# A change to a kernel

A Trainium2 kernel in Tile. Each change is traced through the code before it is run; then its result is given, and at the end why.

## The inputs

From the reference program:

~~~python
D_MODEL = 1024
BATCH = 1
SEQ = 512
DEPTH = 1
CTX_LEN = 256
GRID_W = 64
N_ATTN_HEADS = 16
QK_NOPE_DIM = 64
QK_ROPE_DIM = 32
V_HEAD_DIM = 64
Q_LORA_RANK = 384
KV_LORA_RANK = 256
ROPE_THETA = 10000.0
Q_BLOCK = 128
ATTN_SCALE = (QK_NOPE_DIM + QK_ROPE_DIM) ** -0.5
N_SSD_HEADS = 16
SSD_HEAD_DIM = 64
SSD_GROUPS = 2
HEADS_PER_GROUP = N_SSD_HEADS // SSD_GROUPS
SSD_STATE = 128
SSD_CONV = 5
SSD_CHUNK = 128
D_INNER = N_SSD_HEADS * SSD_HEAD_DIM
GN = SSD_GROUPS * SSD_STATE
XBC_WIDTH = D_INNER + 2 * GN
ATTN_WIDTH = N_ATTN_HEADS * V_HEAD_DIM
MIX_WIDTH = ATTN_WIDTH + D_INNER
D_FF = 2816
FFN_CONV = 3
N_MOD = 6
EPS = 1e-6
IN_SPLITS = (Q_LORA_RANK, KV_LORA_RANK, QK_ROPE_DIM, D_INNER, XBC_WIDTH, 2 * N_SSD_HEADS)
IN_WIDTH = sum(IN_SPLITS)
IN_OFFSETS = tuple(int(o) for o in np.cumsum(IN_SPLITS)[:-1])
kernel_name = "hybrid_mla_ssd_diffusion_layer"
~~~

The reference program's inputs, by name, type and shape:

~~~text
x: float32 [1, 512, 1024]
c: float32 [1, 1024]
ctx: float32 [1, 256, 1024]
c_ctx: float32 [1024]
w_mod: float32 [1, 1024, 6144]
b_mod: float32 [1, 6144]
mix_pre_norm: float32 [1, 1024]
mix_post_norm: float32 [1, 1024]
w_in: float32 [1, 1024, 3264]
q_norm: float32 [1, 384]
w_q_up: float32 [1, 384, 1536]
kv_norm: float32 [1, 256]
w_kv_up: float32 [1, 256, 2048]
ssd_conv_w: float32 [1, 5, 1536]
ssd_conv_b: float32 [1, 1536]
ssd_a_log: float32 [1, 2, 16]
ssd_dt_bias: float32 [1, 2, 16]
ssd_d: float32 [1, 16]
ssd_norm: float32 [1, 1024]
w_out: float32 [1, 2048, 1024]
ffn_pre_norm: float32 [1, 1024]
ffn_post_norm: float32 [1, 1024]
w_up: float32 [1, 1024, 5632]
ffn_conv_w: float32 [1, 3, 2816]
ffn_conv_b: float32 [1, 2816]
w_down: float32 [1, 2816, 1024]
~~~

## The kernel

This version passes the check below. Parts that the changes do not touch are left out, as marked.

~~~python
import collections
import heapq
import math
from contextlib import ExitStack
import numpy as np
import concourse.bass as bass
import concourse.tile as tile
from concourse import mybir
F32 = mybir.dt.float32
F32R = mybir.dt.float32r
AF = mybir.ActivationFunctionType
ALU = mybir.AluOpType
AX = mybir.AxisListType
PSUM = bass.MemoryType.PSUM
P = 128
D = 1024
S = 512
CT = 256
T = S + CT
KD = D // P
NH = 16
NPAIR = NH // 2
NKT = T // P
NX = S // P
DFF = 2816
NF = DFF // P
# ... lines 27 to 33 stand in the diff
               ("cw", 60), ("cb", 12), ("ssdn", 8), ("fw", 66), ("fb", 22),
               ("bmod", 48)):
    PRM[_n] = (_o, _w)
    _o += _w
# ... lines 38 to 45 stand in the diff
def constants():
    c = np.zeros((P, NCST), np.float32)
    def put(name, a):
        o, w = CST[name]
        c[: a.shape[0], o : o + w] = a
    i = np.arange(P)
# ... lines 52 to 76 stand in the diff
IDLE = 22, 13, 13
class Memory:
    def __init__(self, pool, plan=None):
        self.pool, self.plan, self.pieces, self.blocks = pool, plan, [], {}
    def get(self, at, shape, dt=F32):
        n = int(np.prod(shape[1:]))
        i = len(self.pieces)
        if self.plan is None:
            v = self.pool.tile([P, n], dt, name=f"piece{i}", tag=f"piece{i}", bufs=1)[: shape[0], :]
        else:
            (b, o), new = divmod(self.plan[i][0], 4), self.plan[i][1]
            if new:
                self.blocks[b] = self.pool.tile([P, 1024], dt, name=f"block{b}_{i}", tag=f"block{b}", bufs=1)
            v = self.blocks[b][: shape[0], o * 256 : o * 256 + n]
        self.pieces.append((v.tensor.name, (-(-n // 256), dt == F32), at))
        names = "abcde"[: len(shape) - 1]
        if len(shape) > 2:
            v = v.rearrange("p (" + " ".join(names) + ") -> p " + " ".join(names), **dict(zip(names, shape[1:])))
        return v
class Banks:
# ... lines 97 to 103 left out
    def get(self, kind):
        assert self.free[kind], f"no {kind} left"
        o, w = self.free[kind].pop(0)
        v = self.all[:, o : o + w]
        self.held[id(v)] = (v, kind, (o, w))
        return v
    def put(self, *aps):
        for ap in aps:
            _, kind, ow = self.held.pop(id(ap))
            self.free[kind].append(ow)
ENGINES = ("PE", "DVE", "Activation", "Pool", "SP")
# ... lines 115 to 123 left out
def price(x):
# ... lines 125 to 128 left out
    kind = type(x).__name__
    if "DMA" in kind:
# ... lines 131 to 136 left out
    if "Memset" in kind:
# ... lines 138 to 142 left out
    if "Reciprocal" in kind:
        return 69 + 6.25 * n
    if "TensorScalar" in kind and chip and sum(size(o) > 1 for o in ops[1:]) < 2:
# ... lines 146 to 170 left out
def dependences(ins, slots):
# ... lines 172 to 174 left out
    for i, x in enumerate(ins):
        e = engine_of(x)
        for w, l in ((False, x.ins), (True, x.outs)):
            for v in l:
# ... lines 179 to 184 left out
                row = math.prod(b.tensor.shape[1:]) if isinstance(b.tensor, tile.Tile) else 1 << 40
# ... lines 186 to 208 left out
class Graph:
    def __init__(self, preds, eng, dma, cost, share, tables, urgent, opens, shared):
        self.preds, self.eng, self.dma, self.cost, self.share, self.shared = preds, eng, dma, cost, share, shared
        self.tables, self.urgent, self.opens = tables, urgent, opens
# ... lines 213 to 217 left out
        self.before, c = [], 0.0
# ... lines 219 to 229 left out
        g.back, g.tables, g.urgent, g.opens = True, [None] * len(self.preds), (), ()
# ... lines 231 to 247 left out
    def schedule(self, rank, look=0.06):
# ... lines 249 to 251 left out
        later, now = {e: [] for e in ENGINES}, {e: [] for e in ENGINES}
# ... lines 253 to 262 left out
        for _ in range(n):
            while True:
                at = []
# ... lines 266 to 307 left out
def plan(ins, pieces, hints, units, rounds=16):
# ... lines 309 to 313 left out
    cost, share, tables = [price(x) for x in ins], [rows_used(x) for x in ins], [table(x) for x in ins]
    for (a0, a1), (b0, b1) in pins:
        before = [i for i in range(a0, a1) if eng[i] == "PE"][-2:]
# ... lines 317 to 330 left out
        inst, before = [((), -1e9)] * (units // 4), [((), -1e9)] * (units // 4)
        full, places = [set(p) for p in preds], []
        for t, (n, type_), at in pieces:
# ... lines 334 to 381 left out
def build(nc, tc, ctx, a, out, dbg=None, places=None):
    mm = nc.tensor.matmul
    act = nc.scalar.activation
    V, G = nc.vector, nc.gpsimd
    cp = ctx.enter_context(tc.tile_pool(name="cp", bufs=1))
    sl = Memory(ctx.enter_context(tc.tile_pool(name="sl", bufs=1)), places)
    bk = Banks(ctx.enter_context(tc.tile_pool(name="pp", bufs=1, space=PSUM)))
# ... lines 389 to 391 left out
    def c_(shape, name, dt=F32):
        return cp.tile(list(shape), dt, name=name, tag=name, bufs=1)
    def t4(*shape, dt=F32):
        return sl.get(here(), shape or (P, 1024), dt)
    def t2(*shape, dt=F32):
        return sl.get(here(), shape or (P, 512), dt)
    pget, pfree = bk.get, bk.put
    def load(dst, src, q=None):
        (q or nc.sync).dma_start(out=dst, in_=src)
# ... lines 401 to 405 left out
        (lo_eng or V).tensor_tensor(out=lo, in0=src, in1=hi, op=ALU.subtract)
# ... lines 407 to 420 left out
        V.tensor_scalar(out=yt.bitcast(I32), in0=x.bitcast(I32), scalar1=1, scalar2=None, op0=ALU.logical_shift_right)
        V.tensor_scalar(out=x, in0=x, scalar1=-0.5, scalar2=None, op0=ALU.mult)
        V.tensor_scalar(out=yt.bitcast(I32), in0=yt.bitcast(I32), scalar1=-1, scalar2=0x5F3759DF, op0=ALU.mult, op1=ALU.add)
# ... lines 424 to 451 left out
    tables = [(0, cst)]
    def C(name, lo=0, hi=None):
        o, w = CST[name]
        t = next(t for t in reversed(tables) if t[0] <= o)
        return t[1][:, o - t[0] + lo : o - t[0] + (w if hi is None else hi)]
# ... lines 457 to 459 left out
    ident = C("id")
    sel = c_([P, 32], "sel", F32R)
    V.tensor_copy(sel, C("sel"))
# ... lines 463 to 473 left out
        V.scalar_tensor_tensor(out=junk, in0=wt, scalar=0.5, in1=vec, op0=ALU.mult, op1=ALU.mult, accum_out=acc)
    def moddots(k, w0, w1, pm):
        for n, w in enumerate((w0, w1)):
            began = here()
            at = BLOCKS.index(k) - 3 + n
# ... lines 479 to 485 left out
    def token_scale(blocks, n, firsts, kind):
# ... lines 487 to 502 left out
        V.tensor_scalar(out=ss, in0=pS[:, :nt], scalar1=1.0 / D, scalar2=EPS, op0=ALU.mult, op1=ALU.add)
        pfree(pS)
        pr = pget(kind)
# ... lines 506 to 514 left out
        V.scalar_tensor_tensor(out=aa[:, k : k + 1], in0=md[:, 8 + k : 9 + k], scalar=1.0, in1=R("mixpre", k),
                               op0=ALU.add, op1=ALU.mult)
# ... lines 517 to 523 left out
        V.scalar_tensor_tensor(out=lo, in0=xt, scalar=b_, in1=hi, op0=ALU.add, op1=ALU.subtract)
# ... lines 525 to 529 left out
    V.scalar_tensor_tensor(out=cv, in0=th, scalar=1.0, in1=cv, op0=ALU.add, op1=ALU.mult)
    split(cvp[:16], cvp[32:48], cv)
    act(cch, cc, AF.Tanh, scale=0.5)
    V.scalar_tensor_tensor(out=cc, in0=cch, scalar=1.0, in1=cc, op0=ALU.add, op1=ALU.mult)
    V.tensor_scalar(out=cc, in0=cc, scalar1=0.5, scalar2=None, op0=ALU.mult)
    rB, pr, summed, rows = token_scale([xt[k // 2][:, k % 2, :] for k in range(KD)], S, {0: V, 2: V, 4: V, 6: V}, "b")
# ... lines 536 to 554 left out
    def half_of_z(nh, po, wz, k, i):
        for hp, wp in ((0, 0), (0, 1), (1, 0)):
            mm(po[i], lhsT=hx[k][:, hp, i * P : (i + 1) * P], rhs=wz[wp], start=(k == 0 and wp == 0 and hp == 0),
               stop=(k == KD - 1 and hp == 1))
# ... lines 559 to 561 left out
        V.scalar_tensor_tensor(out=zi, in0=zi, scalar=1.0, in1=po[i], op0=ALU.add, op1=ALU.mult)
    kept, products, pmod = {}, {}, pget("m")
    hx.extend([None] * KD)
    for k in BLOCKS:
# ... lines 566 to 574 left out
        modulated(k, xt[k // 2][:, k % 2, :], rB, pr, mod, sx, hx[k][:, 0, :], hx[k][:, 1, :])
        wz = weight(a["wz"][k][:, :512], 512)
        urgent.append(((mark, here()),))
        if k == 0:
            za = [pget("a"), pget("a")]
# ... lines 580 to 588 left out
    pfree(*za, pmod)
    spread(1, csc)
    zb = [pget("b"), pget("b"), pget("s"), pget("m")]
    mark = here()
    wz = [weight(a["wz"][k][:, 512:], 512) for k in range(KD)]
    urgent.append(((mark, here()),))
# ... lines 595 to 601 left out
    pfree(*zb)
    ctt = [t4(P, 4, CT) for _ in range(2)]
    for i in range(2):
        load(ctt[i], a["ct"][:, 4 * i : 4 * i + 4, :])
    rC, pr, *_ = token_scale([ctt[i // 2][:, i % 2 * 2 : i % 2 * 2 + 2, :] for i in range(4)], CT, {0: V}, "a")
    hcp = [t4(P, 2, 2, CT, dt=F32R) for _ in range(4)]
    for k in range(KD):
# ... lines 609 to 611 left out
        modulated(k, ctt[k // 4][:, k % 4, :], rC, pr, modc, scx, hcp[k // 2][:, k % 2, 0, :], hcp[k // 2][:, k % 2, 1, :])
    bk.cut(a=[two(0), two(2)], b=[bank(4), bank(5)], s=[bank(6), bank(7)], m=[])
    def gemm_T(wf, nk, cols, parts=((0, 0), (0, 1), (1, 0))):
        for k in range(nk):
            for pt in parts:
                for po, xf in cols:
                    mm(po, lhsT=wf(k, pt[0]), rhs=xf(k, pt[1]), start=(k == 0 and pt == parts[0]),
                       stop=(k == nk - 1 and pt == parts[-1]))
    hxv = lambda k, p_: hx[k][:, p_, :]
    hcv = lambda k, p_: hcp[k // 2][:, k % 2, p_, :]
# ... lines 622 to 635 stand in the diff
    xs, bn, bct = [None] * 2, [None] * 2, [None] * 2
    def xbc(m):
        w = weight(a["wxbc"][m])
        g = (m % 8) // 4 if m < 8 else m % 2
        pm = pget("a")
        gemm_T(blk(w), KD, both(pm) if m < 10 else ((pm[:, :S], hxv),))
        st = t4(P, T)
        for o, n in ((0, S), (S, CT))[: 2 if m < 10 else 1]:
            act(st[:, o : o + n], pm[:, o : o + n], AF.Identity, scale=cwh[:, m * 5 + 2 : m * 5 + 3], bias=cbh[:, m : m + 1])
# ... lines 645 to 649 left out
        pfree(pm)
        th = t4(P, T)
        n = T if m < 10 else S
# ... lines 653 to 657 left out
        V.scalar_tensor_tensor(out=st, in0=th, scalar=1.0, in1=st, op0=ALU.add, op1=ALU.mult)
        tx, tc_ = pget("b"), pget("b")
        for c in range(NKT):
            o = (c if c < NX else c - NX) * P
            nc.tensor.transpose((tx if c < NX else tc_)[:, o : o + P], st[:, c * P : (c + 1) * P], ident)
        if m < 8:
# ... lines 664 to 666 left out
            for i in range(3):
                src = tx[:, i * 256 : i * 256 + 256] if i < 2 else tc_[:, :256]
                act(xs[g][i][:, :, o : o + P], src.rearrange("p (c n) -> p c n", c=2), AF.Copy)
        else:
            bn[g] = t4(P, NKT, P, dt=F32R), t4(P, NKT, P, dt=F32R)
            act(bct[g][:, 0, :], st[:, :S], AF.Copy)
            for src, o, n in ((tx, 0, NX), (tc_[:, :CT], NX, 2)):
                split(bn[g][0][:, o : o + n], bn[g][1][:, o : o + n], src.rearrange("p (c n) -> p c n", c=n))
        pfree(tx, tc_)
    def latent(wn, nm, width, nrm, extra):
        rawt = []
        for m in range(nm):
            w = weight(a[wn][m])
            pm = pget("a")
            gemm_T(blk(w), KD, both(pm) if width == T else ((pm[:, :S], hxv),))
            rawt.append(t4(P, T) if width == T else t2())
            act(rawt[m], pm[:, :width], AF.Copy)
            pfree(pm)
            yield 8 if width == T else 5
        n_, nt = nm * P, width // P
        ssum = None
        for m in range(nm):
            sq = t4(P, T) if width == T else t2()
# ... lines 690 to 692 left out
            else:
                G.tensor_tensor(out=ssum, in0=ssum, in1=sq, op=ALU.add)
        pS = pget("b")
        for i in range(nt):
            mm(pS[:, i : i + 1], lhsT=ssum[:, i * P : (i + 1) * P], rhs=ones[:, :1], start=True, stop=True)
        ss = small(f"ss{nt}", nt)
        V.tensor_scalar(out=ss, in0=pS[:, :nt], scalar1=n_ * EPS, scalar2=None, op0=ALU.add)
        pfree(pS)
        rb = pget("a")
# ... lines 702 to 704 left out
        V.tensor_scalar(out=g, in0=R(nrm, 0, nm), scalar1=math.sqrt(n_) * extra, scalar2=None, op0=ALU.mult)
# ... lines 706 to 724 left out
    dsk, dtb, alog = hd_[:, :16], hd_[:, 16:48], hd_[:, 48:]
    raw = t2()
    load(raw, a["wkd"])
    wkd = t4(P, KD, 2, 64, dt=F32R)
    split(wkd[:, :, 0, :], wkd[:, :, 1, :], raw.rearrange("p (k m) -> p k m", k=KD))
    pm = pget("a")
    gemm_T(lambda k, p_: wkd[:, k, :, :].rearrange("p s m -> p (s m)"), KD, both(pm), parts=((0, 0), (0, 1)))
    kdl, kd = t4(64, T), t4(64, T)
    act(kdl, pm[64:128, :T], AF.Copy)
    V.tensor_tensor(out=kd, in0=pm[:64, :T], in1=kdl, op=ALU.add)
    pfree(pm)
    for m in (8, 0, 1, 2, 3):
        xbc(m)
    xsc = lambda g, c: xs[g][c // 2][:, c % 2, :]
    pr = pget("b")
    mm(pr[:64, :S], lhsT=C("rot")[:64, :64], rhs=kd[:, :S], start=True, stop=True)
    kc, ks = t2(64, S), t2(64, S)
    V.tensor_tensor(out=kc[32:64], in0=kd[32:64, :S], in1=C("cos")[32:64], op=ALU.mult)
    V.tensor_tensor(out=ks[32:64], in0=pr[32:64, :S], in1=C("sin")[32:64], op=ALU.mult)
    pfree(pr)
    V.tensor_tensor(out=kd[32:64, :S], in0=kc[32:64], in1=ks[32:64], op=ALU.add)
    krx, krc = t4(96, 2, S, dt=F32R), t2(96, 2, CT, dt=F32R)
    for t in (krx, krc):
        G.memset(t[64:96].bitcast(F32), 0.0)
    split(krx[32:64, 0, :], krx[32:64, 1, :], kd[32:64, :S])
    split(krc[32:64, 0, :], krc[32:64, 1, :], kd[32:64, S:])
    tp = pget("b")
    for c in range(NKT):
        nc.tensor.transpose(tp[:, c * 32 : (c + 1) * 32], kd[:32, c * P : (c + 1) * P], ident[:32, :32])
    chunked = lambda t, o, n: t[:, o : o + n * 32].rearrange("p (c h) -> p c h", h=32)
    every = lambda t, n=32: t[:, :n].unsqueeze(1).to_broadcast([P, NKT, n])
    soft = t4(P, 960)
    sv, se, su, sl_, sm = (chunked(soft, 192 * n, NKT) for n in range(5))
    V.tensor_tensor(out=sv, in0=tp[:, :192].rearrange("p (c h) -> p c h", h=32), in1=every(dtb), op=ALU.add)
    pfree(tp)
    V.scalar_tensor_tensor(out=se, in0=sv, scalar=-1.0, in1=sv, op0=ALU.mult, op1=ALU.max)
    act(se, se, AF.Exp, scale=-1.0)
    V.tensor_scalar(out=su, in0=se, scalar1=1.0, scalar2=None, op0=ALU.add)
    act(sl_, su, AF.Ln)
    V.tensor_scalar(out=su, in0=su, scalar1=-1.0, scalar2=None, op0=ALU.add)
    V.tensor_scalar(out=sm, in0=su, scalar1=0.0, scalar2=None, op0=ALU.is_equal)
    V.tensor_tensor(out=sl_, in0=sl_, in1=sm, op=ALU.add)
    V.tensor_tensor(out=su, in0=su, in1=sm, op=ALU.add)
    V.reciprocal(out=su, in_=su)
    V.tensor_tensor(out=sl_, in0=sl_, in1=su, op=ALU.mult)
    V.tensor_tensor(out=sl_, in0=sl_, in1=se, op=ALU.mult)
    V.scalar_tensor_tensor(out=sl_, in0=sv, scalar=0.0, in1=sl_, op0=ALU.max, op1=ALU.add)
    V.tensor_scalar(out=sl_, in0=sl_, scalar1=1e-37, scalar2=None, op0=ALU.max)
    ssd5, ssd3 = t4(P, 960), t2()
    aF, aB, lnd, cum, nb = (chunked(ssd5, 192 * n, NKT) for n in range(5))
    sw, Dt, E = chunked(ssd3, 0, NKT), chunked(ssd3, 192, NKT), chunked(ssd3, 384, NX)
    G.memset(aF, 0.0)
    G.memset(aB, 0.0)
    act(alog, alog, AF.Exp)
    for t, o in ((aF, 0), (aB, 16)):
        V.scalar_tensor_tensor(out=t[:, :, o : o + 16], in0=sl_[:, :, o : o + 16], scalar=-1.0,
                               in1=every(alog[:, o:], 16), op0=ALU.mult, op1=ALU.mult)
    act(lnd, sl_, AF.Ln)
    fl = lambda t: t.rearrange("p c h -> p (c h)")
    pc, pt_ = pget("s"), pget("s")
    mm(pc[:, :192], lhsT=C("trif"), rhs=fl(aF), start=True, stop=False)
    mm(pc[:, :192], lhsT=C("trib"), rhs=fl(aB), start=False, stop=True)
    mm(pt_[:, :192], lhsT=ones, rhs=fl(aF), start=True, stop=False)
    mm(pt_[:, :192], lhsT=ones, rhs=fl(aB), start=False, stop=True)
    V.tensor_copy(fl(cum), pc[:, :192])
    V.tensor_tensor(out=nb, in0=lnd, in1=cum, op=ALU.subtract)
    V.tensor_tensor(out=fl(sw), in0=pt_[:, :192], in1=fl(nb), op=ALU.add)
    act(fl(sw), fl(sw), AF.Exp)
# ... lines 793 to 807 stand in the diff
            if m == 6:
                yield from latent("wckv", 2, T, "kvn", 1.0)
            xbc(m)
            yield 8 if m < 10 else 5
    def bc(ap, n):
# ... lines 813 to 818 stand in the diff
        BT, CTt = bct[g][:, 0, :], bct[g][:, 1, :]
# ... lines 820 to 832 stand in the diff
        state = [None, None]
        for n in range(6):
            for dir_ in range(2):
                c = steps[dir_][n]
                if n >= 2:
                    entering[dir_][c] = state[dir_]
                if n == 5:
                    continue
                new, xw = t2(), t2()
                G.tensor_tensor(out=h8(xw), in0=h8(xsc(g, c)), in1=bc(hd(sw, c, dir_), 64), op=ALU.mult)
                xwp = t2(P, 512, dt=F32R), t2(P, 512, dt=F32R)
                split(*xwp, xw, V)
                pS = pget("s")
                for part, (i, j) in enumerate(((0, 0), (1, 0), (0, 1))):
                    mm(pS, lhsT=bn[g][i][:, c, :], rhs=xwp[j], start=part == 0, stop=part == 2)
                if n == 0:
                    act(new, pS, AF.Copy)
                else:
                    G.tensor_tensor(out=h8(new), in0=h8(state[dir_]), in1=bc(hd(Dt, c, dir_), 64), op=ALU.mult)
                    V.tensor_tensor(out=new, in0=pS, in1=new, op=ALU.add)
                pfree(pS)
                state[dir_] = new
                yield 2.5
        for cp2 in range(2):
# ... lines 857 to 883 stand in the diff
                    split(*ep, entering[dir_][c], V)
                    for part, (i, j_) in enumerate(((0, 0), (1, 0), (0, 1))):
                        mm(pO, lhsT=cp_[:, i, c * P : (c + 1) * P], rhs=ep[j_], start=part == 0, stop=part == 2)
                    to = t2()
                    V.tensor_tensor(out=h8(to), in0=h8(pO), in1=bc(hd(E, c, dir_), 64), op=ALU.mult)
                    pfree(pO)
                    G.tensor_tensor(out=ya, in0=ya, in1=to, op=ALU.add)
                yield 3
                yd = pget("s")
                for e in range(8):
                    mm(yd[:, e * 64 : e * 64 + 64], lhsT=M[e // 4][:, e % 4, j * P : (j + 1) * P],
                       rhs=xsc(g, c)[:, e * 64 : e * 64 + 64], start=True, stop=True)
                V.tensor_tensor(out=ya, in0=yd, in1=ya, op=ALU.add)
                pfree(yd)
                G.tensor_tensor(out=y[c][:, gs], in0=y[c][:, gs], in1=ya, op=ALU.mult)
                act(ya, y[c][:, gs], AF.Square, accum_out=ysq[:, g * NX + c : g * NX + c + 1])
                yield 2.5
    yT = []
    def ssd_finish():
        for c in range(NX):
            V.scalar_tensor_tensor(out=ysq[:, c : c + 1], in0=ysq[:, c : c + 1], scalar=4 * D * EPS,
                                   in1=ysq[:, NX + c : NX + c + 1], op0=ALU.add, op1=ALU.add)
            r = rsqrt(ysq[:, c : c + 1], 1)
            V.tensor_scalar(out=r, in0=r, scalar1=math.sqrt(D), scalar2=None, op0=ALU.mult)
            if c % 2:
                act(y[c], y[c], AF.Copy, scale=r)
# ... lines 910 to 912 left out
        for k in range(KD):
            tp = pget("s")
            for c in range(NX):
                nc.tensor.transpose(tp[:, c * P : (c + 1) * P], y[c][:, k * P : (k + 1) * P], ident)
            if k % 2 == 0:
                yT.append(t4(P, 2, S))
            act(yT[k // 2][:, k % 2, :], tp, AF.Copy, scale=R("ssdn", k))
            pfree(tp)
# ... lines 921 to 926 left out
    r32 = lambda ap: ap.bitcast(F32)
    vN, rope, ready = {}, {}, {}
    def project(hp):
        if hp % 4 == 0:
            vN[hp // 4] = vn = [t4(P, 2, 512) for _ in range(3)]
            wv = [weight(a["wv"][hp // 4, k], 512) for k in range(2)]
            for i in range(NKT):
                pm = pget("p")
                for k in range(2):
                    for xp, wp in ((0, 0), (0, 1), (1, 0)):
                        mm(pm, lhsT=kvt(k, xp, i), rhs=wv[k][wp], start=(k == 0 and wp == 0 and xp == 0),
                           stop=(k == 1 and xp == 1))
                act(vn[i // 2][:, i % 2, :], pm, AF.Copy)
                pfree(pm)
                yield 1.3
        if hp % 2 == 0:
            wr_ = weight(a["wqr"][hp // 2], 384)
            pq = pget("p")
# ... lines 945 to 955 stand in the diff
            split(qrs[:, 0, :], qrs[:, 1, :], qr)
            yield 3
        qrs = rope[hp // 2]
        wq = weight(a["wqn"][hp], 384)
        qt = [t4(P, 2, S, dt=F32R) for _ in range(2)]
        kx = [t4(P, 2, S, dt=F32R) for _ in range(2)]
        kcj = [t2(P, 2, CT, dt=F32R) for _ in range(2)]
        pq = pget("p")
        gemm_T(blk(wq), 3, ((pq, cqv),))
        split(qt[0][:, 0, :], qt[0][:, 1, :], pq)
        pfree(pq)
        wk = weight(a["wk"][hp], 256)
        yield 2
        pk = pget("p")
        gemm_T(blk(wk), 2, ((pk, lambda k, p_: kvx[k][:, p_, :]),))
        split(kx[0][:, 0, :], kx[0][:, 1, :], pk)
        pfree(pk)
        pk = pget("p")
        gemm_T(blk(wk), 2, ((pk[:, :CT], lambda k, p_: kvc[0][:, k, p_, :]),))
        split(kcj[0][:, 0, :], kcj[0][:, 1, :], pk[:, :CT])
        pfree(pk)
# ... lines 977 to 984 stand in the diff
        vsx, vsc = t4(P, NX, 4, 64, dt=F32R), t2(P, 2, 4, 64, dt=F32R)
        for i in range(3):
            dst = vsx[:, 2 * i : 2 * i + 2] if i < 2 else vsc
            vin = vN[hp // 4][i][:, :, (hp % 4) * P : (hp % 4 + 1) * P].rearrange("p c (s d) -> p c s d", s=2)
            act(dst[:, :, 0:4:3, :], vin, AF.Copy)
            G.tensor_tensor(out=dst[:, :, 1:3, :], in0=vin, in1=dst[:, :, 0:4:3, :], op=ALU.subtract)
        ready[hp] = list(zip(qt, kx, kcj)), (vsx, vsc)
        yield 2.5
    def scores(qkk, qi):
        q_, kx_, kc_ = qkk
        sc = pget("sc")
        ox, oc = (0, S) if bk.held[id(sc)][2][0] % 512 == 0 else (CT, 0)
        for part, (x_, y_) in enumerate(((0, 0), (0, 1), (1, 0))):
            for o, n, kk in ((ox, S, kx_), (oc, CT, kc_)):
                mm(sc[:, o : o + n], lhsT=q_[:, x_, qi * P : (qi + 1) * P], rhs=kk[:, y_, :], start=part == 0, stop=part == 2)
        nm, sm_ = small("nm"), small("rs")
        V.reduce_max(nm, sc[:, :T], axis=AX.X, negate=True)
        pe = t4(P, T)
        act(pe, sc[:, :T], AF.Exp, bias=nm, scale=1.0, accum_out=sm_)
        pfree(sc)
        V.reciprocal(out=sm_, in_=sm_)
        G.tensor_tensor(out=pe, in0=pe, in1=sm_.to_broadcast([P, T]), op=ALU.mult)
        return pe, ox, oc
    def transposed(pe, ox, oc, pT, q2):
        pTh, pTl, pTc = pT
        qs_ = slice(q2 * P, (q2 + 1) * P)
        tx, tc_ = pget("t"), pget("t")
        for c in range(NKT):
            o = (c if c < NX else c - NX) * P
            s_ = (ox if c < NX else oc) + o
            nc.tensor.transpose((tx if c < NX else tc_)[:, o : o + P], pe[:, s_ : s_ + P], ident)
# ... lines 1016 to 1018 left out
        pfree(tx, tc_)
    def weighted(po, pT, vs, j, half):
        vst = lambda c: (vs[0][:, c] if c < NX else vs[1][:, c - NX])[:, 2 * j : 2 * j + 2, :].rearrange("p s d -> p (s d)")
        for part in range(2):
            for c in range(NKT):
                rhs = pT[part][:, c, :] if c < NX else pT[2][:, part, c - NX, :]
                mm(po[:, half * 256 : half * 256 + 256], lhsT=vst(c), rhs=rhs, start=(part == 0 and c == 0),
                   stop=(part == 1 and c == NKT - 1))
    def pair_of_heads(hp, ahead):
        if hp not in ready:
            yield from project(hp)
        heads, vs = ready.pop(hp)
        if hp % 2 == 0:
            attn.append(t4(P, 2, S))
        at = attn[hp // 2][:, hp % 2, :]
        for j in range(2):
            if j == 1 and ahead:
                yield from project(hp + 1)
            po = pget("o")
# ... lines 1038 to 1044 left out
            lo_, hi_ = (slice(64, 128), slice(0, 64)) if j == 0 else (slice(0, 64), slice(64, 128))
            ol = t2()
            act(ol[hi_], po[lo_], AF.Copy)
            V.tensor_tensor(out=at[hi_], in0=po[hi_], in1=ol[hi_], op=ALU.add)
            pfree(po)
# ... lines 1050 to 1053 left out
    def projections():
# ... lines 1055 to 1058 left out
        for hp in range(NPAIR):
            yield from pair_of_heads(hp, hp < NPAIR - 1 and alone[0])
# ... lines 1061 to 1065 left out
    bk.free["t"].append(bank(7))
    run(second)
    for hp in range(NPAIR):
        dump(f"attn{hp}", attn[hp // 2][:, hp % 2, :])
    bk.cut(sc=[], o=[], t=[], p=[], a=[two(0), two(2), two(4), two(6)])
    held = nc.dram_tensor("held_rows", (NX, P, D), F32, kind="Internal").ap()
    scratch = nc.dram_tensor("mod_rows", (4, 8, P), F32, kind="Internal").ap()
    def modblock(src, j):
        wt = modcolumn(src * 8 + j)
        moddot(wt, cs, mod[:, src * 8 + j : src * 8 + j + 1])
    def modfinish(n, src, add, nrm, row=True):
        ms = mod[:, src * 8 : src * 8 + 8]
        V.tensor_tensor(out=ms, in0=ms, in1=R("bmod", src * 8, 8), op=ALU.add)
        if nrm is not None:
            V.tensor_scalar(out=ms, in0=ms, scalar1=add, scalar2=math.sqrt(D), op0=ALU.add, op1=ALU.mult)
            V.tensor_tensor(out=ms, in0=ms, in1=R(nrm, 0, 8), op=ALU.mult)
# ... lines 1082 to 1090 stand in the diff
        def one(k, i, w, l, halves=range(2)):
            for lp, wp in ((0, 0), (0, 1), (1, 0)):
                for nh in halves:
                    mm(po[i][:, nh * 512 : nh * 512 + 512], lhsT=l[lp][:, i * P : (i + 1) * P],
                       rhs=w[wp][:, nh * 512 : nh * 512 + 512], start=(k == 0 and lp == 0 and wp == 0),
                       stop=(k == nk - 1 and lp == 1))
        tail = []
        for k in range(nk):
            w, l = wf(k), lf(k)
# ... lines 1100 to 1103 left out
            else:
                tail.append((k, w, l))
        at = []
        for i in range(NX):
            at.append(len(nc.cur_bb.bb.instructions))
            cut = here()
            for halves in (range(2),) if i < NX - 1 else ((0,), (1,)):
                if halves == (1,):
                    pins.append(((cut, here()), (here(), here() + 3 * len(tail))))
                for k, w, l in tail:
                    one(k, i, w, l, halves)
            at[-1] = at[-1], len(nc.cur_bb.bb.instructions)
            done(i, po[i])
            pfree(po[i])
        pins.extend(zip(at, at[1:]))
    def parts(src, apart=True):
        if apart:
            hi, lo = t2(dt=F32R), t2(dt=F32R)
# ... lines 1122 to 1132 left out
    def sumsq(src, cuts):
        c0, n = [], len(cuts)
        for h in cuts:
            c0.append(small("sq0"))
            w = h.stop - h.start
            junk = t4() if w == 1024 else t2()
            act(junk, src[:, h], AF.Square, accum_out=c0[-1])
        if n == 1:
            V.tensor_scalar(out=c0[0], in0=c0[0], scalar1=D * EPS, scalar2=None, op0=ALU.add)
        else:
            V.tensor_scalar(out=c0[0], in0=c0[0], scalar1=c0[1], scalar2=D * EPS, op0=ALU.add, op1=ALU.add)
        return rsqrt(c0[0], 1)
    cuts_of = lambda i: (slice(0, 512), slice(512, 1024)) if i == NX - 1 else (slice(0, 1024),)
    def times_row(to, po, row, cuts):
        for j, h in enumerate(cuts):
            if not j:
                V.tensor_tensor(out=to[:, h], in0=po[:, h], in1=row[:, h], op=ALU.mult)
            else:
                act(to[:, h], po[:, h], AF.Copy)
                G.tensor_tensor(out=to[:, h], in0=to[:, h], in1=row[:, h], op=ALU.mult)
    def after_mix(i, po):
# ... lines 1154 to 1156 left out
        load(xr, a["xn"][:, i, :])
# ... lines 1158 to 1186 left out
        for n, (src, add, nrm) in enumerate(((2, 0.0, "mixpost"), (4, 1.0, "ffnpre"), (3, None, None))):
# ... lines 1188 to 1199 left out
        V.scalar_tensor_tensor(out=cv[:, 1:], in0=gate[:, : S - 1], scalar=R("fw", j * 3), in1=cv[:, 1:], op0=ALU.mult,
                               op1=ALU.add)
        V.scalar_tensor_tensor(out=cv[:, : S - 1], in0=gate[:, 1:S], scalar=R("fw", j * 3 + 2), in1=cv[:, : S - 1],
                               op0=ALU.mult, op1=ALU.add)
        act(cv, cv, AF.Gelu)
        V.tensor_tensor(out=cv, in0=other, in1=cv, op=ALU.mult)
# ... lines 1206 to 1217 left out
    for j, (pu, ws) in enumerate(begun):
        up(j, pu, ws, 256, 512)
        gated(j, pu[:, :S], pu[:, S:], (pu,))
    for j in range(EARLY, NF):
# ... lines 1222 to 1225 left out
        pu = pget("a")
# ... lines 1227 to 1232 left out
    def last(i, n):
# ... lines 1234 to 1236 left out
        V.tensor_scalar(out=ss[:, n - 1 : n], in0=ss[:, n - 1 : n], scalar1=ss[:, 0:1], scalar2=D * EPS,
# ... lines 1238 to 1240 left out
        load(xr, held[i])
        for h in (slice(0, 512), slice(512, 1024)):
            V.scalar_tensor_tensor(out=res[i][:, h], in0=res[i][:, h], scalar=c0, in1=xr[:, h], op0=ALU.mult, op1=ALU.add)
            load(out[i * P : (i + 1) * P, h], res[i][:, h])
    lefts = {}
    for half in range(2):
        c0_ = half * 512
        po = [pget("a") for _ in range(NX)]
        def products(k, i, w, l):
            for lp, wp in ((0, 0), (0, 1), (1, 0)):
                mm(po[i], lhsT=l[lp][:, i * P : (i + 1) * P], rhs=w[wp], start=(k == 0 and lp == 0 and wp == 0),
                   stop=(k == NF - 1 and lp == 1))
        tail = []
        for k in range(NF):
# ... lines 1255 to 1260 left out
            else:
                tail.append((k, w, lefts[k]))
        at = []
        for i in range(NX):
# ... lines 1265 to 1267 left out
            at.append((began, here()))
            to = res[i][:, c0_ : c0_ + 512]
            act(t2(), po[i], AF.Square, accum_out=sums[i][:, half : half + 1])
            V.tensor_tensor(out=to, in0=po[i], in1=g2[:, c0_ : c0_ + 512], op=ALU.mult)
            pfree(po[i])
            if half:
                last(i, 2)
        pins.extend(zip(at, at[1:]))
    return sl.pieces, (pins, urgent, holds)
def lay_out(inputs):
    g = {k: np.asarray(v) for k, v in inputs.items()}
    c = np.ascontiguousarray
    x, cx = g["x"][0], g["ctx"][0]
    fT = lambda m: c(m.T.reshape(KD, P, -1).transpose(1, 0, 2))
    nat = lambda m: c(m.reshape(-1, P, D).transpose(1, 0, 2))
    def mt(w, n=P):
        kk = w.shape[0] // P
        return c(w.reshape(kk, P, -1, n).transpose(2, 1, 0, 3).reshape(-1, P, kk * n))
# ... lines 1286 to 1291 stand in the diff
    pc = lambda v: v.reshape(-1, P).T
    prm = np.zeros((P, NPRM), np.float32)
    def put(name, m):
        o, w = PRM[name]
        prm[: m.shape[0], o : o + w] = m
    put("mixpre", pc(g["mix_pre_norm"][0]))
    put("mixpost", pc(g["mix_post_norm"][0]))
    put("ffnpre", pc(g["ffn_pre_norm"][0]))
    put("ffnpost", pc(g["ffn_post_norm"][0]))
    put("qn", pc(g["q_norm"][0]))
    put("kvn", pc(g["kv_norm"][0]))
    put("cw", g["ssd_conv_w"][0].T.reshape(12, P, 5).transpose(1, 0, 2).reshape(P, 60))
    put("cb", pc(g["ssd_conv_b"][0]))
    put("ssdn", pc(g["ssd_norm"][0]))
    put("fw", g["ffn_conv_w"][0].T.reshape(NF, P, 3).transpose(1, 0, 2).reshape(P, 66))
    put("fb", pc(g["ffn_conv_b"][0]))
    put("bmod", pc(g["b_mod"][0]))
    wmod = c(g["w_mod"][0].T.reshape(48, P, D))
    for j in ON_PE:
        for i in (j, KD + j):
            wmod[i] = wmod[i].reshape(P, KD, P).transpose(2, 1, 0).reshape(P, D)
    return {
        "cc": c(np.stack([g["c"].reshape(KD, P).T, g["c_ctx"].reshape(KD, P).T], 2).reshape(P, 2 * KD)),
        "xt": fT(x), "ct": fT(cx), "xn": nat(x), "cn": nat(cx),
        "cv": c(np.concatenate([g["c"].reshape(KD, P), g["c_ctx"].reshape(KD, P)], 0)),
# ... lines 1317 to 1324 stand in the diff
class Traced(Exception):
# ... lines 1326 to 1332 stand in the diff
    with tile.TileContext(nc, schedule_with_timeline_sim=True, **kw) as tc, ExitStack() as ctx:
        tiles, hints = build(nc, tc, ctx, a, out, dbg, planned and planned[1])
        ins = [x for x in nc.cur_bb.bb.instructions]
        real = [x for x in ins if x.outs]
        if planned is None:
            at = np.cumsum([0] + [1 if x.outs else 0 for x in ins])
            raise Traced([(t, k, int(at[i])) for t, k, i in tiles],
                         tuple([tuple((int(at[i]), int(at[j])) for i, j in p) for p in h] for h in hints), real)
        follows = mybir.DependencyInfo(mybir.DependencyClass.NoSync, mybir.DependencyReason.DATA)
# ... lines 1342 to 1345 left out
def program(arrays, dbg_shapes=None, **kw):
# ... lines 1347 to 1350 left out
    return trace(arrays, plan(ins, tiles, hints, UNITS), dbg_shapes, **kw)
def kernel(**inputs):
# ... lines 1353 to 1356 left out
    return r.results[0]["out_0_dram"].reshape(1, S, D)
~~~

## The check

Each version is built for the chip and then run in the instruction-level simulator with its race detector on. The run must end, and the outputs must be finite and agree with the reference within bounds. A version can fail by a data race, a semaphore race, a deadlock, NaN or inf, wrong values, a read of memory that it has not written, or a refusal by the build. The simulator fills memory that was never written with NaN and refuses most reads of bytes that still belong to an earlier tile. Tile gives a tile its slot at its first write; tiles of one tag take their slots in the order in which the code first writes them, while other ready work may be reordered; a deadlock over slots is found when the kernel is built.

## Change 1, to the kernel above

~~~diff
--- before.py
+++ after.py
@@ -27,7 +27,6 @@
 EPS = 1e-6
 SCALE = (64 + 32) ** -0.5
 GRID_W = 64
-BIG = 1e30
 PRM = {}
 _o = 0
 for _n, _w in (("mixpre", 8), ("mixpost", 8), ("ffnpre", 8), ("ffnpost", 8), ("qn", 3), ("kvn", 2),
@@ -38,8 +37,7 @@
 NPRM = _o
 CST = {}
 _o = 0
-for _n, _w in (("id", 128), ("sel", 32), ("rot", 128), ("trif", 128), ("trib", 128), ("capf", 128), ("capb", 128),
-               ("cos", 512), ("sin", 512)):
+for _n, _w in (("id", 128), ("sel", 32), ("rot", 128), ("trif", 128), ("trib", 128), ("cos", 512), ("sin", 512)):
     CST[_n] = (_o, _w)
     _o += _w
 NCST = _o
@@ -52,25 +50,21 @@
     put("id", np.eye(P))
     put("trif", (i[:, None] <= i[None, :]))
     put("trib", (i[:, None] >= i[None, :]))
-    put("capf", np.where(i[:, None] <= i[None, :], 0.0, -BIG))
-    put("capb", np.where(i[:, None] >= i[None, :], 0.0, -BIG))
-    rot = np.zeros((P, P))
-    for m in range(P):
-        if m % 16 < 8:
-            rot[m + 8, m] = -1.0
-        else:
-            rot[m - 8, m] = 1.0
+    rot = np.zeros((64, P))
+    for m in range(16):
+        rot[48 + m, 32 + m] = 1.0
+        rot[32 + m, 48 + m] = -1.0
     put("rot", rot)
     t = np.arange(S)
     inv = np.float32(10000.0) ** (-np.arange(0, 16, 2, dtype=np.float32) / np.float32(16))
     ar = (t // GRID_W).astype(np.float32)[:, None] * inv
     ac = (t % GRID_W).astype(np.float32)[:, None] * inv
-    ang = np.concatenate([ar, ar, ac, ac], -1).astype(np.float64)
-    put("cos", np.tile(np.cos(ang).T, (4, 1)))
-    put("sin", np.tile(np.sin(ang).T, (4, 1)))
+    ang = np.concatenate([ar, ac], -1).astype(np.float64)
+    put("cos", np.tile(np.cos(ang).T, (8, 1)))
+    put("sin", np.where(i[:, None] < 64, -1, 1) * np.tile(np.sin(ang).T, (8, 1)))
     put("sel", np.tile(np.eye(32), (2, 1)))
     return c
-UNITS, EDGE, MARGIN = 200, 168, 2500
+UNITS, EDGE, MARGIN = 212, 168, 2500
 STEP = {1: 1, 2: 2, 3: 4, 4: 4}
 ON_PE = 2, 4, 6
 BLOCKS = 0, 2, 1, 4, 3, 6, 5, 7
@@ -622,14 +616,9 @@
     both = lambda pm: ((pm[:, :S], hxv), (pm[:, S:T], hcv))
     blk = lambda w: (lambda k, p_: w[p_][:, k * P : (k + 1) * P])
     load(cst[:, P + 32 :], a["cst"][:, P + 32 : 2 * P + 32])
-    for name, w, get in (("trif", 512, t2), ("cos", 1024, t4)):
-        tables.append((CST[name][0], get()))
+    for name, w, get in (("trif", 256, t2), ("cos", 1024, t4)):
+        tables.append((CST[name][0], get(P, w)))
         load(tables[-1][1], a["cst"][:, tables[-1][0] : tables[-1][0] + w])
-    capi, caps = c_([P, P], "capi", F32R), t2(P, 4, P, dt=F32R)
-    G.tensor_copy(capi, ident)
-    for i in range(4):
-        G.tensor_copy(caps[:, i, :], C("capf" if i < 2 else "capb"))
-    caps = caps.rearrange("p a b -> p (a b)")
     cwh, cbh = c_([P, 60], "cwh"), c_([P, 12], "cbh")
     V.tensor_scalar(out=cwh, in0=R("cw", 0, 60), scalar1=0.5, scalar2=None, op0=ALU.mult)
     V.tensor_scalar(out=cbh, in0=R("cb", 0, 12), scalar1=0.5, scalar2=None, op0=ALU.mult)
@@ -793,15 +782,19 @@
     act(fl(Dt), pt_[:, :192], AF.Exp)
     act(fl(E), fl(cum[:, :NX, :]), AF.Exp)
     pfree(pc, pt_)
-    chl = t2(P, S, dt=F32R)
-    G.memset(chl[64:].bitcast(F32), 0.0)
+    cbias = t2()
+    nbd, skip = (cbias[:, o : o + 64].rearrange("p (c h) -> p c h", h=16) for o in (0, 64))
+    dtb_ = sl_
+    V.tensor_tensor(out=nbd, in0=nb[:, :NX, :16], in1=nb[:, :NX, 16:], op=ALU.subtract)
+    cumT = t2(32, S)
     pq = pget("s")
     for c in range(NX):
         mm(pq[:32, c * P : (c + 1) * P], lhsT=aF[:, c, :], rhs=C("trif"), start=True, stop=False)
         mm(pq[:32, c * P : (c + 1) * P], lhsT=aB[:, c, :], rhs=C("trib"), start=False, stop=True)
-    act(chl[:32], pq[:32], AF.Copy)
-    V.tensor_tensor(out=chl[32:64], in0=pq[:32], in1=chl[:32], op=ALU.subtract)
+    act(cumT, pq[:32], AF.Copy)
     pfree(pq)
+    cumR = nc.dram_tensor("cum_rows", (2, 16, S), F32, kind="Internal").ap()
+    load(cumR.rearrange("d h t -> (d h) t"), cumT)
     dump("cum", fl(cum))
     def rest_of_in():
         for m in (9, 4, 5, 6, 7):
@@ -813,6 +806,8 @@
         return ap.unsqueeze(len(ap.shape)).to_broadcast(list(ap.shape) + [n])
     h8 = lambda ap: ap.rearrange("p (h q) -> p h q", h=8)
     y = z
+    later = C("trif").bitcast(mybir.dt.int32).unsqueeze(1).to_broadcast([P, 2, P])
+    cbd = c_([P, 2 * NX], "cbd")
     ysq = c_([P, 2 * NX], "ysq")
     def ssd(g):
         hd = lambda t, c, dir_: t[:, c, dir_ * 16 + g * 8 : dir_ * 16 + g * 8 + 8]
@@ -820,13 +815,20 @@
         gs = slice(g * 512, g * 512 + 512)
         cp_ = t4(P, 2, S, dt=F32R)
         split(cp_[:, 0, :], cp_[:, 1, :], CTt)
-        cbt = t2()
+        cbt, dg = t2(), t2()
         pcb = pget("s")
         for c in range(NX):
             mm(pcb[:, c * P : (c + 1) * P], lhsT=BT[:, c * P : (c + 1) * P], rhs=CTt[:, c * P : (c + 1) * P],
                start=True, stop=True)
         act(cbt, pcb, AF.Copy)
         pfree(pcb)
+        G.tensor_tensor(out=dg.rearrange("p (c n) -> p c n", c=NX), in0=cbt.rearrange("p (c n) -> p c n", c=NX),
+                        in1=ident.unsqueeze(1).to_broadcast([P, NX, P]), op=ALU.mult)
+        V.reduce_sum(cbd[:, g * NX : g * NX + NX], dg.rearrange("p (c n) -> p c n", c=NX), axis=AX.X)
+        for c in range(NX):
+            V.scalar_tensor_tensor(out=skip[:, c, g * 8 : g * 8 + 8], in0=dtb_[:, c, 16 + g * 8 : 24 + g * 8],
+                                   scalar=cbd[:, g * NX + c : g * NX + c + 1], in1=dsk[:, g * 8 : g * 8 + 8], op0=ALU.mult,
+                                   op1=ALU.add)
         yield 1
         entering = [[None] * NX for _ in range(2)]
         steps = {0: [4, 5, 0, 1, 2, 3], 1: [5, 4, 3, 2, 1, 0]}
@@ -857,27 +859,20 @@
             M = [t4(P, 4, 256) for _ in range(2)]
             for e in range(8):
                 h = g * 8 + e
-                pdf = pget("s")
-                for dir_ in range(2):
-                    mm(pdf[:, dir_ * 256 : dir_ * 256 + 256],
-                       lhsT=sel[:, dir_ * 16 + h : dir_ * 16 + h + 1].to_broadcast([P, P]),
-                       rhs=chl[:, cp2 * 256 : cp2 * 256 + 256], start=dir_ == 0, stop=False)
-                mm(pdf, lhsT=capi, rhs=caps, start=False, stop=True)
-                df = t2()
-                for dir_ in range(2):
-                    for j in range(2):
-                        o = (dir_ * 2 + j) * P
-                        act(df[:, o : o + P], pdf[:, o : o + P], AF.Exp,
-                            bias=nb[:, cp2 * 2 + j, dir_ * 16 + h : dir_ * 16 + h + 1])
-                pfree(pdf)
-                Me = M[e // 4][:, e % 4, :]
-                G.tensor_tensor(out=Me, in0=df[:, :256], in1=df[:, 256:], op=ALU.add)
-                V.tensor_tensor(out=Me, in0=Me, in1=cbt[:, cp2 * 256 : cp2 * 256 + 256], op=ALU.mult)
+                df, at = t2(P, 2, 256), slice(cp2 * 256, cp2 * 256 + 256)
+                load(df, cumR[:, h, at].unsqueeze(0).to_broadcast([P, 2, 256]))
+                cols = lambda dir_, j: df[:, dir_, j * P : (j + 1) * P]
+                for j in range(2):
+                    V.tensor_scalar(out=cols(0, j), in0=cols(0, j), scalar1=nbd[:, cp2 * 2 + j, h : h + 1], scalar2=None, op0=ALU.add)
+                V.copy_predicated(df[:, 1, :].rearrange("p (c n) -> p c n", c=2), later, df[:, 0, :].rearrange("p (c n) -> p c n", c=2))
+                for j in range(2):
+                    act(cols(1, j), cols(1, j), AF.Exp, bias=nb[:, cp2 * 2 + j, 16 + h : 17 + h])
+                V.tensor_tensor(out=M[e // 4][:, e % 4, :], in0=df[:, 1, :], in1=cbt[:, at], op=ALU.mult)
                 yield 1.5
             for j in range(2):
                 c = cp2 * 2 + j
                 ya = t2()
-                G.tensor_tensor(out=h8(ya), in0=h8(xsc(g, c)), in1=bc(dsk[:, g * 8 : g * 8 + 8], 64), op=ALU.mult)
+                G.tensor_tensor(out=h8(ya), in0=h8(xsc(g, c)), in1=bc(skip[:, c, g * 8 : g * 8 + 8], 64), op=ALU.mult)
                 for dir_ in range(2):
                     pO = pget("s")
                     ep = t2(P, 512, dt=F32R), t2(P, 512, dt=F32R)
@@ -945,11 +940,9 @@
             gemm_T(blk(wr_), 3, ((pq, cqv),))
             qr, qsn = t2(), t2()
             act(qr, pq, AF.Copy)
+            for to, of in ((slice(0, 64), slice(64, 128)), (slice(64, 128), slice(0, 64))):
+                V.tensor_tensor(out=qsn[to], in0=pq[of], in1=C("sin")[to], op=ALU.mult)
             pfree(pq)
-            pr = pget("p")
-            mm(pr, lhsT=C("rot"), rhs=qr, start=True, stop=True)
-            V.tensor_tensor(out=qsn, in0=pr, in1=C("sin"), op=ALU.mult)
-            pfree(pr)
             G.tensor_tensor(out=qr, in0=qr, in1=C("cos"), op=ALU.mult)
             G.tensor_tensor(out=qr, in0=qr, in1=qsn, op=ALU.add)
             rope[hp // 2] = qrs = t4(P, 2, S, dt=F32R)
@@ -977,8 +970,9 @@
         for t_ in (qt, kx, kcj):
             nc.sync.dma_start(out=r32(t_[1][:64]), in_=r32(t_[0][64:128]))
         for j in range(2):
-            r0 = ((hp % 2) * 2 + j) * 32
-            nc.sync.dma_start(out=r32(qt[j][64:96]), in_=r32(qrs[r0 : r0 + 32]))
+            r0 = ((hp % 2) * 2 + j) * 16
+            for o in range(2):
+                nc.sync.dma_start(out=r32(qt[j][64 + 16 * o : 80 + 16 * o]), in_=r32(qrs[64 * o + r0 : 64 * o + r0 + 16]))
             nc.sync.dma_start(out=r32(qt[j][96:128]), in_=r32(krx[64:96]))
             nc.sync.dma_start(out=r32(kx[j][64:128]), in_=r32(krx[32:96]))
             nc.sync.dma_start(out=r32(kcj[j][64:128]), in_=r32(krc[32:96]))
@@ -1082,9 +1076,9 @@
         if not row:
             return
         with nc.allow_non_contiguous_dma(reason="a column to a row"):
-            G.dma_start(out=scratch[n].rearrange("j p -> p j"), in_=ms)
+            nc.scalar.dma_start(out=scratch[n].rearrange("j p -> p j"), in_=ms)
         row = t4()
-        G.dma_start(out=row, in_=scratch[n : n + 1].rearrange("o j p -> o (j p)").to_broadcast([P, D]))
+        nc.scalar.dma_start(out=row, in_=scratch[n : n + 1].rearrange("o j p -> o (j p)").to_broadcast([P, D]))
         return row
     def natural_gemm(nk, wf, lf, done, beside_=lambda k: None, keep=4):
         po = [pget("a") for _ in range(NX)]
@@ -1286,6 +1280,8 @@
     win = g["w_in"][0]
     cq, ckv, kr, z, xbc, dt = np.split(win, np.cumsum([384, 256, 32, 1024, 1536]), axis=1)
     wq = g["w_q_up"][0].reshape(384, NH, 96)
+    turn = np.array([i % 8 + 16 * (i % 16 // 8) + 8 * (i // 16) for i in range(32)])
+    wqr = wq[:, :, 64 + turn].reshape(384, 4, 4, 2, 16).transpose(0, 1, 3, 2, 4).reshape(384, 512)
     wkv = g["w_kv_up"][0].reshape(256, NH, 128)
     up = g["w_up"][0]
     up = np.stack([up[:, :DFF].reshape(D, NF, P), up[:, DFF:].reshape(D, NF, P)], 2).reshape(D, 2 * DFF)
@@ -1317,8 +1313,8 @@
         "wmod": wmod,
         "prm": prm, "cst": constants(), "hd": c(np.concatenate([g[n].reshape(1, -1) for n in ("ssd_d", "ssd_dt_bias", "ssd_a_log")], 1)),
         "wz": c(z.reshape(KD, P, D)), "wxbc": mt(xbc), "wckv": mt(ckv), "wcq": mt(cq),
-        "wkd": mt(np.concatenate([dt, kr], 1), 64)[0],
-        "wqn": mt(c(wq[:, :, :64]).reshape(384, 1024)), "wqr": mt(c(wq[:, :, 64:]).reshape(384, 512)),
+        "wkd": mt(np.concatenate([dt, kr[:, turn]], 1), 64)[0],
+        "wqn": mt(c(wq[:, :, :64]).reshape(384, 1024)), "wqr": mt(c(wqr)),
         "wk": mt(c(wkv[:, :, :64]).reshape(256, 1024)), "wv": c(wkv[:, :, 64:].reshape(2, P, 2, 512).transpose(2, 0, 1, 3)),
         "wout": c(g["w_out"][0].reshape(16, P, D)), "wup": mt(up), "wdn": c(g["w_down"][0].reshape(NF, P, D)),
     }
@@ -1326,7 +1322,7 @@
     pass
 def trace(arrays, planned=None, dbg_shapes=None, **kw):
     import concourse.bacc as bacc
-    nc = bacc.Bacc("TRN2", target_bir_lowering=False, num_devices=1)
+    nc = bacc.Bacc("TRN2", target_bir_lowering=False, num_devices=1, dynamic_dma_scratch_size=4096)
     a = {n: nc.dram_tensor(f"in_{n}_dram", v.shape, F32, kind="ExternalInput").ap() for n, v in arrays.items()}
     out = nc.dram_tensor("out_0_dram", (S, D), F32, kind="ExternalOutput").ap()
     dbg = {n: nc.dram_tensor(f"dbg_{n}", s, F32, kind="ExternalOutput").ap() for n, s in (dbg_shapes or {}).items()}
~~~

### Trace

1. The hunks, in order.
- Constants: `capf`, `capb` and `BIG` go; `rot` is rebuilt; `ang`, `cos` and `sin` take a 16-row period with a sign; UNITS goes from 200 to 212.
- Tables: the `trif` piece is 256 wide; `capi` and `caps` go.
- Decay setup: `chl` goes; `cbias` (`nbd`, `skip`), `cumT` and DRAM `cumR` come in.
- `ssd`: `later`, `cbd` and `dg` are added, and the decay matrix uses a DMA, `copy_predicated` and one Exp.
- `project`: the rotation is a half swap, and the `qrs` rows are indexed in 16s.
- `modfinish`: two DMAs move from Pool to the Activation queue.
- `lay_out`: `turn` and `wqr`. `trace`: DMA scratch of 4096.

2. Table offsets. id 0, sel 128, rot 160, trif 288, trib 416, cos 544, sin 1056, NCST 1568. The rot load covers 160:288. The trif piece covers 288:544, which is trif and trib. The cos piece covers 544:1568. `C` picks the last table with start <= o: trib 416 gives table 288 and columns 128:256; sin gives table 544 and columns 512:1024. Every read falls inside its piece.

3. Key rotation. Does the reordered weight match the new tables? `turn` for i=0..7 gives 0..7, for 8..15 gives 16..23, for 16..23 gives 8..15, for 24..31 gives 24..31. The old pairs were (m, m+8) within each 16; new positions m and m+16 hold exactly those pairs. The angles are ar for m<8 and ac for 8..15, repeated every 16 rows, so both members of a pair agree. For the key at rows 32:64, the product is out[32+m] = kd[48+m] and out[48+m] = -kd[32+m]. `sin` rows below 64 are negated, giving -x2·sin and +x1·sin. This is the same rotation as before. `rot` has 64 rows; `put` writes 64, and the read is `[:64, :64]`.

4. Query rotation. `wqr` is reshaped to (384, 4, 4, 2, 16) and transposed, so the column is group·128 + half·64 + head·16 + d. `qsn[0:64]` takes `pq[64:128]` with negative sin; `qsn[64:128]` takes `pq[0:64]` with positive sin. That is right for both halves, and row mod 16 selects the angle. One input is PSUM and the other SBUF, so the two-SBUF-input quadrant hazard that the Trainium skill describes under "Two Vector instructions with no wait between them" does not apply. The reads of `pq` by ACT and V precede `pfree(pq)`; the same-bank pair is ordered by Tile's bank tracking.
Row copies: hp=3, j=1 gives r0=48, with sources 48:64 and 112:128 and destinations 64:80 and 80:96. hp=0, j=0 gives 0:16 and 64:80. Key rows 64:96 have the same half order. Rows 96:128 of `qt` are still filled from the zeroed `krx[64:96]`.

5. Who writes `cumR` before it is read? `act(cumT, pq[:32], AF.Copy)` fills 32 rows and `load(cumR.rearrange("d h t -> (d h) t"), cumT)` fills all 32·512 elements. Rows 0..15 are forward (aF has only columns :16 nonzero) and 16..31 backward. The read `cumR[:, h, at]` is 2 by 256, broadcast to [128, 2, 256], equal in shape to `df`. For g=0, e=0, cp2=0 it is h=0, columns 0:256; for g=1, e=7, cp2=1 it is h=15, columns 256:512.
DMA issue order alone would not cover this read after write. `held` and `scratch` already pass through plain Internal DRAM tensors, and Tile derives the waits from access history. The inner lines of `dependences` are left out. The range test there is unseen, but non-tile tensors are explicitly handled by `1 << 40`.

6. Decay arithmetic. Can excluded positions overflow? `nbd` is nbf - nbb. `cols(0,j)` becomes cumf[t] + nbf[s] - nbb[s]. `later` is trif as int32, 0x3F800000 where s <= t and zero elsewhere. After the predicated copy, the Exp with bias nbb gives exp(cumf+nbf) for s <= t and exp(cumb+nbb) for s > t. Each is the decaying side, so no growing exponent reaches Exp. The diagonal lacks dt_b·CB.
`skip` = dt_b[c]·cbd + D supplies it: `dtb_` aliases `sl_` at columns 16+g·8, and `cbd` sums cbt times identity, i.e. CB[s,s]. `ya` multiplies x by `skip`. The total is equal to the old sum.

7. Initialisation and views. `cbias` holds 512 columns; `nbd` uses 0:64 and `skip` 64:128. `nbd` is wholly written before `ssd`. `skip` is written for c=0..3 at the group's eight heads, the same ones read later. `cbd[:, g*4 : g*4+4]` is written by `reduce_sum` before the four scalar reads. `df` is filled by DMA before V touches it. `M[e // 4][:, e % 4, :]` gets all eight slices. Clean.

8. Operand rules. In `copy_predicated`, the output, mask and data are each [128, 2, 128]; mask and data both start at partition 0 in SBUF, all 4-byte. The mask's middle step of zero is only a read. The ident and mask broadcasts are reads too. Pool operations touch only SBUF: `dg`, `cbt`, `ident`. Bias `nb[:, c, 16+h:17+h]` ends at 32 for h=15. No PSUM output from a narrow dtype appears.

9. Precision. The forward exponent now passes through subtracting nbb and adding it back, in fp32. Cumulative values would have to be very large before this error mattered; the fp32 cumulative row also replaces the two-part fp32r one. No visible breach.

10. Space. 212 units of 1 KiB plus 4 KiB of scratch is 216 KiB, against 200 plus 16 = 216 KiB before. The `cp` pool loses `capi` (512 bytes) and gains `cbd` (32 bytes). Of 224 KiB, the sum does not rise. Can the smaller scratch hurt Pool DMAs? The visible ones moved to `nc.scalar`; other callers passing a Pool queue to `load` would be in left-out lines. The column-to-row DMA has 1024 single-element descriptors, about 64 per engine, far below the 65,535 bound the Trainium skill states for HWDGE under "DMA: Bandwidth & Descriptors". The write and broadcast read of `scratch` remain a tracked dependency.

11. Banks and lifetimes. `pdf` and `pr` vanish together with their `pfree` calls, so the rings stay balanced. `soft` and the trif piece live longer, but `pieces` are placed from a fresh trace that includes these reads. Whether the planner fits them is not visible; 12 more units and the dropped pieces (`caps`, `chl`) help.

12. Weighing. No fault was found on the printed lines. The riskiest new access is the broadcast read of `cumR`, closed by the single full `load(cumR..., cumT)` and the DRAM dependency that `held` also relies on. Residual risk lies in the unseen planner and in the builder's acceptance of the predicated copy. The forecast is that the version should pass.

Verdict before the run: it passes the check (chance of passing: 82 in 100).

### Result

The version passed the check.

## Why change 1 passed

A near version produced NaN or inf:

~~~text
NonfiniteError: dt.float32@block52_90_519_set+384:[[1024, 128], [1, 128]]_acted has 166 nonfinite elements, 1.01318359375%
~~~

From that version to this one:

~~~diff
--- before.py
+++ after.py
@@ -28,5 +28,4 @@
 SCALE = (64 + 32) ** -0.5
 GRID_W = 64
-BIG = 3e38
 PRM = {}
 _o = 0
@@ -784,4 +783,8 @@
     act(fl(E), fl(cum[:, :NX, :]), AF.Exp)
     pfree(pc, pt_)
+    cbias = t2()
+    nbd, skip = (cbias[:, o : o + 64].rearrange("p (c h) -> p c h", h=16) for o in (0, 64))
+    dtb_ = sl_
+    V.tensor_tensor(out=nbd, in0=nb[:, :NX, :16], in1=nb[:, :NX, 16:], op=ALU.subtract)
     cumT = t2(32, S)
     pq = pget("s")
@@ -804,4 +807,6 @@
     h8 = lambda ap: ap.rearrange("p (h q) -> p h q", h=8)
     y = z
+    later = C("trif").bitcast(mybir.dt.int32).unsqueeze(1).to_broadcast([P, 2, P])
+    cbd = c_([P, 2 * NX], "cbd")
     ysq = c_([P, 2 * NX], "ysq")
     def ssd(g):
@@ -811,13 +816,18 @@
         cp_ = t4(P, 2, S, dt=F32R)
         split(cp_[:, 0, :], cp_[:, 1, :], CTt)
-        cbt = t4(P, 2, S)
+        cbt, dg = t2(), t2()
         pcb = pget("s")
         for c in range(NX):
             mm(pcb[:, c * P : (c + 1) * P], lhsT=BT[:, c * P : (c + 1) * P], rhs=CTt[:, c * P : (c + 1) * P],
                start=True, stop=True)
-        for dir_, tri in enumerate(("trif", "trib")):
-            V.tensor_tensor(out=cbt[:, dir_, :].rearrange("p (c n) -> p c n", c=NX), in0=pcb.rearrange("p (c n) -> p c n", c=NX),
-                            in1=C(tri).unsqueeze(1).to_broadcast([P, NX, P]), op=ALU.mult)
+        act(cbt, pcb, AF.Copy)
         pfree(pcb)
+        G.tensor_tensor(out=dg.rearrange("p (c n) -> p c n", c=NX), in0=cbt.rearrange("p (c n) -> p c n", c=NX),
+                        in1=ident.unsqueeze(1).to_broadcast([P, NX, P]), op=ALU.mult)
+        V.reduce_sum(cbd[:, g * NX : g * NX + NX], dg.rearrange("p (c n) -> p c n", c=NX), axis=AX.X)
+        for c in range(NX):
+            V.scalar_tensor_tensor(out=skip[:, c, g * 8 : g * 8 + 8], in0=dtb_[:, c, 16 + g * 8 : 24 + g * 8],
+                                   scalar=cbd[:, g * NX + c : g * NX + c + 1], in1=dsk[:, g * 8 : g * 8 + 8], op0=ALU.mult,
+                                   op1=ALU.add)
         yield 1
         entering = [[None] * NX for _ in range(2)]
@@ -852,15 +862,16 @@
                 df, at = t2(P, 2, 256), slice(cp2 * 256, cp2 * 256 + 256)
                 load(df, cumR[:, h, at].unsqueeze(0).to_broadcast([P, 2, 256]))
-                for dir_ in range(2):
-                    for j in range(2):
-                        dj = df[:, dir_, j * P : (j + 1) * P]
-                        act(dj, dj, AF.Exp, bias=nb[:, cp2 * 2 + j, dir_ * 16 + h : dir_ * 16 + h + 1])
-                V.scalar_tensor_tensor(out=df, in0=df, scalar=BIG, in1=cbt[:, :, at], op0=ALU.min, op1=ALU.mult)
-                G.tensor_tensor(out=M[e // 4][:, e % 4, :], in0=df[:, 0, :], in1=df[:, 1, :], op=ALU.add)
+                cols = lambda dir_, j: df[:, dir_, j * P : (j + 1) * P]
+                for j in range(2):
+                    V.tensor_scalar(out=cols(0, j), in0=cols(0, j), scalar1=nbd[:, cp2 * 2 + j, h : h + 1], scalar2=None, op0=ALU.add)
+                V.copy_predicated(df[:, 1, :].rearrange("p (c n) -> p c n", c=2), later, df[:, 0, :].rearrange("p (c n) -> p c n", c=2))
+                for j in range(2):
+                    act(cols(1, j), cols(1, j), AF.Exp, bias=nb[:, cp2 * 2 + j, 16 + h : 17 + h])
+                V.tensor_tensor(out=M[e // 4][:, e % 4, :], in0=df[:, 1, :], in1=cbt[:, at], op=ALU.mult)
                 yield 1.5
             for j in range(2):
                 c = cp2 * 2 + j
                 ya = t2()
-                G.tensor_tensor(out=h8(ya), in0=h8(xsc(g, c)), in1=bc(dsk[:, g * 8 : g * 8 + 8], 64), op=ALU.mult)
+                G.tensor_tensor(out=h8(ya), in0=h8(xsc(g, c)), in1=bc(skip[:, c, g * 8 : g * 8 + 8], 64), op=ALU.mult)
                 for dir_ in range(2):
                     pO = pget("s")
~~~

The place most easily broken is the Exp that builds the decay matrix. For each pair of positions one direction decays, and the other has a growing exponent.

The near version ran `act(dj, dj, AF.Exp, bias=nb[...])` over both directions unmasked. Only afterwards did it cap with `scalar=BIG, op0=ALU.min` and multiply by the triangular `cbt`. Its message names an `_acted` tensor at +384 with shape 128 by 128. If the piece starts its block, that is `dir_` 1, `j` 1 (256 + 128). The 166 nonfinite elements are 166/16384 = 1.0132%. The activation output was already nonfinite. On the decaying side the exponent is at most ln dt, because the `a` terms are never positive, so the overflow is on the excluded side, and the later minimum came too late for the check. The rule comes from the message: nothing nonfinite in the output of an Exp.

The passing version chooses before Exp. `V.tensor_scalar` adds `nbd`, which is nbf - nbb. `V.copy_predicated(..., later, ...)` writes the forward exponent where s <= t, and Exp then adds nbb. Every position gets cumf+nbf or cumb+nbb on its decaying side. The diagonal keeps only the forward term, and `skip` = dt_b·CB + D restores the backward one. Whether inf, capped to 3e38 and multiplied by zero, would have harmed a chip was not run.

The trace in hindsight. The forecast was right. Step 6 decided it: it asked "can excluded positions overflow?" and followed both sides of `later` to the decaying exponent, then recovered the diagonal through `skip`. Recounted: NCST 1568; r0 = 48 for hp=3, j=1; 212 + 4 = 200 + 16 = 216 KiB; 1024 elements over 16 engines = 64.

Step 12 named the `cumR` read as riskiest, though the near run points at the Exp of step 6. Steps 5, 10 and 11 leaned on left-out parts of `dependences`, `plan` and other callers. The pass settles, for this build and simulator, that the planner fits, that the predicated copy is accepted, that the `cumR` read raises no race, and that the precision of step 9 is within bounds.

To carry over. When a change computes a two-sided decay with Exp, check that the excluded side is removed from the exponent before Exp, because a clamp or zero mask afterwards does not stop a finiteness check on the Exp output. When one side replaces a sum, check that the diagonal's other term is added elsewhere.
